# Order of the output epilogue on the vector engine: the last output units and the finishing of the second-to-last row tile

A Trainium2 kernel in raw Bass, reviewed for correctness before it was run.

## The reference

~~~python
import math
import jax, jax.numpy as jnp
from jax import lax
import numpy as np
D_MODEL = 1024
BATCH = 1
SEQ = 512
DEPTH = 1
DIFF_HEADS = 4
DIFF_QK_DIM = 64
DIFF_V_DIM = 2 * DIFF_QK_DIM
DIFF_WIDTH = DIFF_HEADS * DIFF_V_DIM
MOBA_HEADS = 8
MOBA_HEAD_DIM = 64
MOBA_WIDTH = MOBA_HEADS * MOBA_HEAD_DIM
MOBA_BLOCK = 256
MOBA_TOPK = 3
MOBA_Q_CHUNK = 16
MIX_WIDTH = DIFF_WIDTH + MOBA_WIDTH
IN_WIDTH = 4 * DIFF_WIDTH + 4 * MOBA_WIDTH
N_BUCKETS = 32
MAX_DISTANCE = 128
N_BIAS_HEADS = DIFF_HEADS + MOBA_HEADS
Q_BLOCK = 128
NORM_EPS = 1e-6
SUBLN_EPS = 1e-5
NEG = -1e30
kernel_name = "hymba_diff_moba_hybrid"
def rmsnorm(x, g, eps=NORM_EPS):
    xf = x.astype(jnp.float32)
    ms = jnp.mean(xf * xf, axis=-1, keepdims=True)
    return (xf * lax.rsqrt(ms + eps) * g.astype(jnp.float32)).astype(x.dtype)
def rel_bucket(dist):
    n = jnp.maximum(dist, 0)
    max_exact = N_BUCKETS // 2
    nf = jnp.maximum(n, 1).astype(jnp.float32)
    large = max_exact + (jnp.log(nf / max_exact) / math.log(MAX_DISTANCE / max_exact)
                         * (N_BUCKETS - max_exact)).astype(jnp.int32)
    large = jnp.minimum(large, N_BUCKETS - 1)
    return jnp.where(n < max_exact, n, large)
def diff_attention(q, k, v, lam, lambda_init, subln_g, bias_tab):
    B, H, S = q.shape[0], q.shape[1], q.shape[2]
    scale = DIFF_QK_DIM ** -0.5
    nqb = S // Q_BLOCK
    q_blocks = jnp.moveaxis(q.reshape(B, H, nqb, Q_BLOCK, 2, DIFF_QK_DIM), 2, 0)
    k_pos = jnp.arange(S)
    def one_block(args):
        qb, blk = args
        q_pos = blk * Q_BLOCK + jnp.arange(Q_BLOCK)
        dist = q_pos[:, None] - k_pos[None, :]
        bias = jnp.moveaxis(bias_tab[rel_bucket(dist)], -1, 0)
        logits = jnp.einsum('bhqcd,bhkcd->bhcqk', qb, k).astype(jnp.float32) * scale
        logits = logits + bias[None, :, None].astype(jnp.float32)
        logits = jnp.where(dist >= 0, logits, -jnp.inf)
        p = jax.nn.softmax(logits, axis=-1)
        w = p[:, :, 0] - lam * p[:, :, 1]
        return jnp.einsum('bhqk,bhkd->bhqd', w.astype(v.dtype), v)
    out = lax.map(one_block, (q_blocks, jnp.arange(nqb)))
    out = jnp.moveaxis(out, 0, 2).reshape(B, H, S, DIFF_V_DIM)
    return rmsnorm(out, subln_g, SUBLN_EPS) * (1.0 - lambda_init)
def moba_attention(q, k, v, bias_tab):
    B, H, S, D = q.shape
    scale = D ** -0.5
    nb = -(-S // MOBA_BLOCK)
    pad = nb * MOBA_BLOCK - S
    kp = jnp.pad(k, ((0, 0), (0, 0), (0, pad), (0, 0)))
    vp = jnp.pad(v, ((0, 0), (0, 0), (0, pad), (0, 0)))
    kb = kp.reshape(B, H, nb, MOBA_BLOCK, D)
    vb = vp.reshape(B, H, nb, MOBA_BLOCK, D)
    k_mean = jnp.mean(kb.astype(jnp.float32), axis=3)
    top = max(1, min(MOBA_TOPK, nb - 1))
    bias_flat = bias_tab.T.reshape(-1)
    head_off = (jnp.arange(H) * N_BUCKETS)[None, :, None, None, None]
    nc = S // MOBA_Q_CHUNK
    q_chunks = jnp.moveaxis(q.reshape(B, H, nc, MOBA_Q_CHUNK, D), 2, 0)
    gather_blocks = jax.vmap(jax.vmap(lambda blocks, idx: blocks[idx]))
    blk_off = jnp.arange(MOBA_BLOCK)
    def one_chunk(args):
        qb, ci = args
        t0 = ci * MOBA_Q_CHUNK
        q_pos = t0 + jnp.arange(MOBA_Q_CHUNK)
        cur = t0 // MOBA_BLOCK
        gate = jnp.einsum('bhqd,bhnd->bhqn', qb.astype(jnp.float32), k_mean)
        gate = jnp.where(jnp.arange(nb) < cur, gate, NEG)
        _, idx = lax.top_k(gate, top)
        valid = idx < cur
        k_sel = gather_blocks(kb, idx)
        v_sel = gather_blocks(vb, idx)
        k_sel_pos = idx[..., None] * MOBA_BLOCK + blk_off
        s_sel = jnp.einsum('bhqd,bhqtkd->bhqtk', qb, k_sel).astype(jnp.float32) * scale
        dist_sel = q_pos[:, None, None] - k_sel_pos
        s_sel = s_sel + bias_flat[head_off + rel_bucket(dist_sel)].astype(jnp.float32)
        s_sel = jnp.where(valid[..., None], s_sel, -jnp.inf)
        s_sel = s_sel.reshape(B, H, MOBA_Q_CHUNK, top * MOBA_BLOCK)
        k_own = lax.dynamic_slice_in_dim(kb, cur, 1, axis=2)[:, :, 0]
        v_own = lax.dynamic_slice_in_dim(vb, cur, 1, axis=2)[:, :, 0]
        dist_own = q_pos[:, None] - (cur * MOBA_BLOCK + blk_off)[None, :]
        bias_own = jnp.moveaxis(bias_tab[rel_bucket(dist_own)], -1, 0)
        s_own = jnp.einsum('bhqd,bhkd->bhqk', qb, k_own).astype(jnp.float32) * scale
        s_own = s_own + bias_own[None].astype(jnp.float32)
        s_own = jnp.where(dist_own >= 0, s_own, -jnp.inf)
        p = jax.nn.softmax(jnp.concatenate([s_sel, s_own], axis=-1), axis=-1)
        p_sel = p[..., :top * MOBA_BLOCK].reshape(B, H, MOBA_Q_CHUNK, top, MOBA_BLOCK)
        p_own = p[..., top * MOBA_BLOCK:]
        return (jnp.einsum('bhqtk,bhqtkd->bhqd', p_sel.astype(v.dtype), v_sel)
                + jnp.einsum('bhqk,bhkd->bhqd', p_own.astype(v.dtype), v_own))
    out = lax.map(one_chunk, (q_chunks, jnp.arange(nc)))
    return jnp.moveaxis(out, 0, 2).reshape(B, H, S, D)
def setup_inputs(seed: int = 0) -> dict:
    key = jax.random.key(seed)
    ks = jax.random.split(key, 8)
    x = jax.random.normal(ks[0], (BATCH, SEQ, D_MODEL), jnp.float32)
    norm_pre_g = 1.0 + 0.02 * jax.random.normal(ks[1], (DEPTH, D_MODEL), jnp.float32)
    w_in = jax.random.normal(ks[2], (DEPTH, D_MODEL, IN_WIDTH), jnp.float32) * D_MODEL ** -0.5
    diff_lambda = 0.1 * jax.random.normal(ks[3], (DEPTH, 4, DIFF_QK_DIM), jnp.float32)
    diff_subln_g = 1.0 + 0.02 * jax.random.normal(ks[4], (DEPTH, DIFF_V_DIM), jnp.float32)
    w_out = jax.random.normal(ks[5], (DEPTH, MIX_WIDTH, D_MODEL), jnp.float32) * MIX_WIDTH ** -0.5
    norm_post_g = 1.0 + 0.02 * jax.random.normal(ks[6], (DEPTH, D_MODEL), jnp.float32)
    rel_bias = 0.2 * jax.random.normal(ks[7], (N_BUCKETS, N_BIAS_HEADS), jnp.float32)
    return {"x": x, "norm_pre_g": norm_pre_g, "w_in": w_in, "diff_lambda": diff_lambda,
            "diff_subln_g": diff_subln_g, "w_out": w_out, "norm_post_g": norm_post_g,
            "rel_bias": rel_bias}
def reference(x, norm_pre_g, w_in, diff_lambda, diff_subln_g, w_out, norm_post_g, rel_bias):
    B, S, _ = x.shape
    splits = [DIFF_WIDTH, 2 * DIFF_WIDTH, 3 * DIFF_WIDTH, 4 * DIFF_WIDTH,
              4 * DIFF_WIDTH + MOBA_WIDTH, 4 * DIFF_WIDTH + 2 * MOBA_WIDTH,
              4 * DIFF_WIDTH + 3 * MOBA_WIDTH]
    bias_diff = rel_bias[:, :DIFF_HEADS]
    bias_moba = rel_bias[:, DIFF_HEADS:]
    for layer in range(DEPTH):
        h = rmsnorm(x, norm_pre_g[layer])
        u = jnp.einsum('bsd,de->bse', h, w_in[layer])
        dq, dk, dv, dg, mq, mk, mv, mg = jnp.split(u, splits, axis=-1)
        lambda_init = 0.8 - 0.6 * math.exp(-0.3 * layer)
        lp = diff_lambda[layer].astype(jnp.float32)
        lam = jnp.exp(jnp.sum(lp[0] * lp[1])) - jnp.exp(jnp.sum(lp[2] * lp[3])) + lambda_init
        to_qk = lambda t: jnp.transpose(t.reshape(B, S, DIFF_HEADS, 2, DIFF_QK_DIM), (0, 2, 1, 3, 4))
        dvh = jnp.transpose(dv.reshape(B, S, DIFF_HEADS, DIFF_V_DIM), (0, 2, 1, 3))
        a_out = diff_attention(to_qk(dq), to_qk(dk), dvh, lam, lambda_init,
                               diff_subln_g[layer], bias_diff)
        a_out = jnp.transpose(a_out, (0, 2, 1, 3)).reshape(B, S, DIFF_WIDTH) * jax.nn.silu(dg)
        to_h = lambda t: jnp.transpose(t.reshape(B, S, MOBA_HEADS, MOBA_HEAD_DIM), (0, 2, 1, 3))
        b_out = moba_attention(to_h(mq), to_h(mk), to_h(mv), bias_moba)
        b_out = jnp.transpose(b_out, (0, 2, 1, 3)).reshape(B, S, MOBA_WIDTH) * jax.nn.silu(mg)
        y = jnp.einsum('bse,ed->bsd', jnp.concatenate([a_out, b_out], axis=-1), w_out[layer])
        x = x + rmsnorm(y, norm_post_g[layer])
    return x
_drawn_inputs = setup_inputs
def setup_inputs(seed=0):
    import zlib
    import numpy as np
    out = dict(_drawn_inputs(seed))
    spreads = {}
    factors = {'diff_lambda': 8.0, 'diff_subln_g': 4.119, 'norm_post_g': 3.88}
    for name, (base, spread) in spreads.items():
        noise = np.random.default_rng([zlib.crc32(name.encode()), seed]).standard_normal(out[name].shape)
        drawn = base * np.exp(spread * noise) if base else spread * noise
        out[name] = __import__('jax').numpy.asarray(drawn.astype(out[name].dtype))
    for name, factor in factors.items():
        out[name] = (out[name] * factor).astype(out[name].dtype)
    return out
~~~

## The kernel before

This version passed the check below.

Parts that the change does not touch are left out, as marked.

~~~python
import math
from contextlib import ExitStack
import concourse.bass as bass
from concourse import mybir
def bass_hymba_diff_moba_layer(
    nc: bass.Bass,
    x: bass.AP,
    norm_pre_g: bass.AP,
    w_in: bass.AP,
    diff_lambda: bass.AP,
    diff_subln_g: bass.AP,
    w_out: bass.AP,
    norm_post_g: bass.AP,
    rel_bias: bass.AP,
    out: bass.AP,
):
    fp32 = mybir.dt.float32
    fp16 = mybir.dt.float16
    ALU = mybir.AluOpType
    ACT = mybir.ActivationFunctionType
    P = 128
    SEQ, DM = x.shape[1], x.shape[2]
    TILES = SEQ // P
    KT = DM // P
    WIDTH = SEQ
    DH = 64
    CHUNKS = WIDTH // P
    DIFF_HEADS = 4
    HEADS = rel_bias.shape[1]
    BUCKETS = rel_bias.shape[0]
    MAX_DISTANCE = 128
    NORM_EPS, SUBLN_EPS = 1e-6, 1e-5
    LAMBDA_INIT = 0.8 - 0.6 * math.exp(-0.3 * 0)
    MASKED = -3e38
    W_SCALE = 64.0
    Q_SCALE = DH ** -0.5 / W_SCALE
    U_SCALE = 1.0 / W_SCALE
    ROOT_MEAN = DM ** -0.5
    GATE_SCALE = 2.0 * W_SCALE
    D = WIDTH
    GROUPS = [("v", 0, 2 * D), ("q", 0, 0), ("k", 0, D), ("q", 1, 4 * D), ("k", 1, 5 * D), ("v", 1, 6 * D),
              ("g", 1, 7 * D), ("g", 0, 3 * D)]
    GROUP = {(kind, region): g for g, (kind, region, _) in enumerate(GROUPS)}
    IN_UNITS = len(GROUPS) * TILES
    Y_UNITS = 2 * TILES
    UNITS = IN_UNITS + Y_UNITS
    QUARTERS = 4 * (len(GROUPS) + 2)
    FIRST = [("v", 0, t) for t in range(TILES)] + [("q", 0, 0), ("q", 0, 1), ("k", 0, 0)]
    ORDER = FIRST + [("k", 0, 1), ("q", 0, 2), ("q", 0, 3), ("k", 0, 2), ("k", 0, 3)]
# ... lines 50 to 52 left out
    UNIT = {name: u for u, name in enumerate(ORDER)}
    FIRST_UNITS = len(FIRST)
# ... lines 55 to 57 left out
    LAST_OF_GROUP = [max(u for u in range(UNITS) if unit_of(u)[3] == g) for g in range(len(GROUPS) + 2)]
    STEPS = [(0, t, c) for c in range(CHUNKS) for t in (3, 0, 2, 1)]
    STEPS += [(1, t, c) for t in range(TILES) for c in range(CHUNKS)]
    NSTEP = len(STEPS)
    SLOTS = NSTEP + 2
    HALF = NSTEP // 2
    MORE = [j for j in range(HALF) if j % 2 == 0] + [20, 22] + list(range(24, 32))
    shares = [(2, 2) if j in MORE else (2, 1) for j in range(SLOTS)]
    quarters = iter((u, q) for u in range(FIRST_UNITS, UNITS) for q in range(4))
    FILL = [tuple([next(quarters) for _ in range(n)] for n in share) for share in shares]
    FILL_END = [[u for part in FILL[j] for u, q in part if q == 3] for j in range(SLOTS)]
    WARM_UP = (8, 2, 8)
    XRES_SLOT = {29 + t: t for t in range(TILES)}
    STORE_SLOT = {32: 0, 33: 1}
    LAST_UNIT = UNITS - 1
    FILL_LAST = [uq for uq in quarters if uq[0] < LAST_UNIT]
    FILL_LAST.sort(key=lambda uq: (uq[0] == LAST_UNIT - 1) * (1 + uq[1] // 2))
    HALF_COLS = [slice(0, WIDTH // 2), slice(WIDTH // 2, WIDTH)]
    LAST_UNITS = [u for u, q in FILL_LAST if q == 3]
    SPLIT_AT_UNIT = [[4], [5, 6], [7, 8], [9, 10], [11], [12], [13]]
    SPLIT_SLOTS = [0, 1] + list(range(4, 12)) + list(range(13, 29))
    SPLIT_IN_SLOT = [[14 + n for n, slot in enumerate(SPLIT_SLOTS) if slot == j] for j in range(SLOTS)]
    TURN_ORDER = [(t, half) for t in range(TILES) for half in range(2)]
    TURN_SLOT = {26: [(0, 0), (0, 1)], 27: [(1, 0), (1, 1)], 31: [(2, 0), (2, 1)], 33: [(3, 0)]}
    POST_SLOT = {(r, n): r * HALF + 4 * n + 5 for r in range(2) for n in range(4)}
    X_PARTS = [2] + [1] * (TILES - 1)
# ... lines 84 to 95 left out
    ROW = SEQ + P
    bias_rows = nc.dram_tensor("bias_rows", (HEADS, ROW), fp32, kind="Internal")
# ... lines 98 to 107 left out
    with ctx:
        def sb(name, shape, dt=fp32):
            return ctx.enter_context(nc.sbuf_tensor(name, shape, dt))
        def sem(name):
            return ctx.enter_context(nc.semaphore(name))
# ... lines 113 to 165 left out
        unit_ps = ctx.enter_context(nc.psum_tensor("unit_ps", [P, 2, 512], fp32))
        score_ps = ctx.enter_context(nc.psum_tensor("score_ps", [P, 4, 512], fp32))
        o_ps = ctx.enter_context(nc.psum_tensor("o_ps", [P, 2, 512], fp32))
# ... lines 169 to 239 left out
        def _(sp):
# ... lines 241 to 259 left out
            def turn_a(t, half):
                n = TURN_ORDER.index((t, half))
                if t >= 2:
                    sp.wait_ge(unit_done, UNIT["y", 1, t - 2] + 1)
                sp.wait_ge(a_split, n + 1)
                sp.dma_start_transpose(at[t % 2][:, 8 * half:8 * half + 8, :], a_halves[half])\
# ... lines 266 to 385 left out
        def _(pe):
# ... lines 387 to 431 left out
            def scores(i):
                r, t, c = STEPS[i]
                ch, n = r * CHUNKS + c, (t + 1) * P
                pe.wait_ge(unit_freed, UNIT["q", r, c] + 1)
                pe.wait_ge(unit_freed, UNIT["k", r, c] + 1)
                if i >= 2:
                    pe.wait_ge(logits_ready, 2 * (i - 1))
# ... lines 439 to 446 left out
            def values(i):
                r, t, c = STEPS[i]
                o = i // 4
                if i % 4 == 0 and o >= 2:
                    pe.wait_ge(o_freed, o - 1)
                pe.wait_ge(unit_freed, UNIT["v", r, t] + 1)
                pe.wait_ge(p_turned[i % 2], 16 * (i // 2 + 1))
                width = 2 * DH // (1 + r)
# ... lines 455 to 643 left out
        def _(dve):
            def split(n):
                g, k = n // 4, 2 * (n % 4)
                dve.wait_ge(split_hi, n + 1)
                src = stage[:, n % 4, :].rearrange("p (k n) -> p k n", k=2)
                if g < len(GROUPS):
                    nc.vector.scalar_tensor_tensor(w_lo[:, g % 3, k, :], src[:, 0, :], g_cols[:, k:k + 1],
                                                   w_hi[:, g % 3, k, :], ALU.mult, ALU.subtract)
                    nc.vector.scalar_tensor_tensor(w_lo[:, g % 3, k + 1, :], src[:, 1, :],
                                                   g_cols[:, k + 1:k + 2], w_hi[:, g % 3, k + 1, :], ALU.mult,
                                                   ALU.subtract).then_inc(split_lo, 1)
                else:
                    nc.vector.scalar_tensor_tensor(w_lo[:, g % 3, k:k + 2, :], src, W_SCALE,
                                                   w_hi[:, g % 3, k:k + 2, :], ALU.mult,
                                                   ALU.subtract).then_inc(split_lo, 1)
            def unit(u):
                kind, r, i, g = unit_of(u)
                src = unit_ps[:, u % 2, :]
                if kind == "y":
                    dve.wait_ge(y_squared, u - IN_UNITS + 1)
                    if u == IN_UNITS:
                        dve.wait_ge(gpost_loaded, 16)
                    if i >= 2:
                        dve.wait_ge(stored[i % 2], 16)
                    cols = slice(r * WIDTH, (r + 1) * WIDTH)
                    nc.vector.tensor_tensor(y_sb[:, i % 2, cols], src, g_row[:, cols], ALU.mult)\
                        .then_inc(y_weighted, 1)
                    return
                dve.wait_ge(unit_read, u + 1)
                if kind == "g" and r == 0:
                    nc.vector.scalar_tensor_tensor(tanh_sb[:, u % 2, :], tanh_sb[:, u % 2, :], 1.0, src,
                                                   ALU.add, ALU.mult).then_inc(unit_freed, 1)
                    dve.wait_ge(unit_freed, u + 1)
                    dve.wait_ge(diff_normed, DIFF_HEADS)
                    nc.vector.tensor_tensor(gates[:, 0, i, :], gates[:, 0, i, :], tanh_sb[:, u % 2, :],
                                            ALU.mult).then_inc(diff_gated, 1)
                    return
                if kind == "g":
                    ins = nc.vector.scalar_tensor_tensor(gates[:, r, i, :], tanh_sb[:, u % 2, :], 1.0, src,
                                                         ALU.add, ALU.mult)
                else:
                    if kind == "v":
                        hi, lo = (a[:, i, r * WIDTH:(r + 1) * WIDTH] for a in (v_hi, v_lo))
                    elif kind == "q":
                        hi, lo = (a[:, r * CHUNKS + i, :] for a in (q_hi, q_lo))
                    else:
                        hi, lo = (a[:, r * CHUNKS + i, :] for a in (k_hi, k_lo))
                    ins = nc.vector.scalar_tensor_tensor(lo, src, Q_SCALE if kind == "q" else U_SCALE, hi,
                                                         ALU.mult, ALU.subtract)
                ins.then_inc(unit_freed, 1)
            def x_norm(t, part=0):
                dve.wait_ge(x_rstd_ready, t + 1)
                n = DM // X_PARTS[t]
                cols = slice(part * n, (part + 1) * n)
                nc.vector.tensor_scalar(x_sb[:, t, cols], x_sb[:, t, cols], x_rstd[:, t:t + 1], 1.0,
                                        ALU.mult, ALU.mult).then_inc(xs_ready, 1)
            def x_lo(t, part=0):
                dve.wait_ge(ht_hi_ready, x_count(t, part))
                dst, src = x_part(t, part)
                nc.vector.tensor_tensor(dst[:, 1], src, dst[:, 0], ALU.subtract).then_inc(ht_ready, 1)
            def logits(i):
                r, t, c = STEPS[i]
                n = (t + 1) * P
                if i >= 2:
                    dve.wait_ge(p_hi_ready, i - 1)
                    dve.wait_ge(p_split, i - 1)
                dve.wait_ge(score_ready, i + 1)
                if i == HALF:
                    dve.wait_ge(strips_loaded[1], 16)
                for m in range(2):
                    h = c if r == 0 else DIFF_HEADS + 2 * c + m
                    nc.vector.tensor_tensor_reduce(out=probs[:, i % 2, m, 0:n], in0=score_ps[:, 2 * (i % 2) + m, 0:n],
                                                   in1=strips[:, h, 0:n][:, ::-1], scale=-1.0, scalar=-MASKED,
                                                   op0=ALU.add, op1=ALU.min,
                                                   accum_out=negmax[:, i, m:m + 1]).then_inc(logits_ready, 1)
            def normalizers(i):
                r, t, c = STEPS[i]
                n = (t + 1) * P
                dve.wait_ge(exp_done, 2 * (i + 1))
                nc.vector.reciprocal(rsums[:, place(i), :], sums[:, place(i), :]).then_inc(rsum_ready, 1)
                if r == 0:
                    dve.wait_ge(rsum_ready, i + 1)
                    if i == 0:
                        dve.wait_ge(lam_ready, 1)
                    nc.vector.scalar_tensor_tensor(ratio[:, i:i + 1], rsums[:, place(i), 1:2], neglam[:, :],
                                                   sums[:, place(i), 0:1], ALU.mult, ALU.mult)\
                        .then_inc(ratio_ready, 1)
                    dve.wait_ge(ratio_ready, i + 1)
                    p0, p1 = probs[:, i % 2, 0, 0:n], probs[:, i % 2, 1, 0:n]
                    nc.vector.scalar_tensor_tensor(p0, p1, ratio[:, i:i + 1], p0, ALU.mult,
                                                   ALU.add).then_inc(combined, 1)
            def p_lo(i):
                r, t, c = STEPS[i]
                n = (t + 1) * P
                dve.wait_ge(p_hi_ready, i + 1)
                hi, lo = (p_halves[:, i % 2, h * p_blocks(i) * P:(h + 1) * p_blocks(i) * P]
                          .rearrange("p (m n) -> p m n", m=1 + r) for h in range(2))
                nc.vector.tensor_tensor(lo, probs[:, i % 2, 0:1 + r, 0:n], hi, ALU.subtract)\
                    .then_inc(p_split, 1)
            def a_lo(t, half):
                dve.wait_ge(a_hi_ready, TURN_ORDER.index((t, half)) + 1)
                dve.wait_ge(gated if half else diff_gated, t + 1)
                nc.vector.scalar_tensor_tensor(a_halves[half][:, WIDTH:2 * WIDTH], gates[:, half, t, :],
                                               1.0 / GATE_SCALE, a_halves[half][:, 0:WIDTH], ALU.mult,
                                               ALU.subtract).then_inc(a_split, 1)
            def head_rows(r, n, dst):
                i0 = r * HALF + 4 * n
                o = i0 // 4
                dve.wait_ge(values_done, i0 + 4)
                dve.wait_ge(rsum_ready, i0 + 4)
                heads = 4 * (1 + r)
                f = rsums[:, i0:i0 + 4, 0] if r == 0 else rsums[:, i0:i0 + 4, :].rearrange("p i m -> p (i m)")
                nc.vector.tensor_tensor(dst, o_ps[:, o % 2, :].rearrange("p (h d) -> p h d", h=heads),
                                        f.unsqueeze(2).to_broadcast([P, heads, WIDTH // heads]),
                                        ALU.mult).then_inc(o_freed, 1)
            def gate_moba(t):
                if t:
                    dve.wait_ge(gated, t)
                head_rows(1, t, heads_out[:, :].rearrange("p (h d) -> p h d", h=2 * CHUNKS))
                dve.wait_ge(o_freed, TILES + t + 1)
                nc.vector.tensor_tensor(gates[:, 1, t, :], heads_out[:, :], gates[:, 1, t, :],
                                        ALU.mult).then_inc(gated, 1)
            def weigh_half(half, src):
                cols = slice(WIDTH + HALF_COLS[half].start, WIDTH + HALF_COLS[half].stop)
                nc.vector.tensor_tensor(y_sb[:, (TILES - 1) % 2, cols], src, g_row[:, cols], ALU.mult)\
                    .then_inc(y_weighted, 1)
            def finish_rows(t):
                i = t
                parts = 1 if t < TILES - 1 else 2
                dve.wait_ge(y_weighted, 2 * (i + 1) + (t == TILES - 1))
                dve.wait_ge(y_rstd_ready, i + 1)
                dve.wait_ge(xres_loaded[t], 16)
                for part in range(parts):
                    cols = slice(part * DM // parts, (part + 1) * DM // parts)
                    nc.vector.scalar_tensor_tensor(y_sb[:, t % 2, cols], y_sb[:, t % 2, cols],
                                                   y_rstd[:, t:t + 1], stage[:, t, cols], ALU.mult,
                                                   ALU.add).then_inc(y_ready, 1)
            dve.wait_ge(x_loaded[0], 16)
            nc.vector.tensor_tensor_reduce(out=heads_out[:, :], in0=x_sb[:, 0, DM // 2:], in1=x_sb[:, 0, DM // 2:],
                                           scale=1.0 / DM, scalar=NORM_EPS, op0=ALU.mult, op1=ALU.add,
                                           accum_out=x_half_sq[:, :]).then_inc(x_half_squared, 1)
            dve.wait_ge(g_turned, 1)
            nc.vector.tensor_scalar(g_cols[:, :], unit_ps[:, 0, 0:KT], W_SCALE, 1.0, ALU.mult,
                                    ALU.mult).then_inc(g_scaled, 1)
            dve.wait_ge(g_scaled, 1)
            x_norm(0, 0)
            x_norm(0, 1)
            split(0)
            x_lo(0, 0)
            x_lo(0, 1)
            split(1)
            x_norm(1)
            split(2)
            split(3)
            x_norm(2)
            x_lo(1)
            x_norm(3)
            dve.wait_ge(small_loaded, 32)
            dve.wait_ge(x_half_squared, 1)
            for i in range(2):
                nc.vector.tensor_tensor_reduce(out=heads_out[:, i * DH:(i + 1) * DH], in0=lam_in[:, 2 * i, :],
                                               in1=lam_in[:, 2 * i + 1, :], scale=1.0, scalar=0.0,
                                               op0=ALU.mult, op1=ALU.add,
                                               accum_out=lam_dot[:, i:i + 1]).then_inc(lam_dots, 1)
            for u in range(FIRST_UNITS):
                if u + 2 < TILES:
                    x_lo(u + 2)
                for n in SPLIT_AT_UNIT[u]:
                    split(n)
                unit(u)
                if u == 2:
                    dve.wait_ge(lam_exps, 1)
                    nc.vector.scalar_tensor_tensor(neglam[:, :], lam_exp[:, 1:2], -LAMBDA_INIT,
                                                   lam_exp[:, 0:1], ALU.add, ALU.subtract)\
                        .then_inc(lam_ready, 1)
            dve.wait_ge(strips_loaded[0], 16)
            for j in range(SLOTS):
                if j < NSTEP:
                    logits(j)
                if j >= 1 and j <= NSTEP:
                    p_lo(j - 1)
                for t, half in TURN_SLOT.get(j, []):
                    a_lo(t, half)
                if j < NSTEP:
                    normalizers(j)
                for (r, n), s in POST_SLOT.items():
                    if s == j and r == 1:
                        gate_moba(n)
                for (r, n), s in POST_SLOT.items():
                    if s == j - 1 and r == 0:
                        head_rows(0, n, gates[:, 0, :, n * P:(n + 1) * P])
                for t in range(TILES - 1):
                    if UNIT["y", 1, t] in (FILL_END[j - 1] if j else []):
                        finish_rows(t)
                for n in SPLIT_IN_SLOT[j]:
                    split(n)
                for u in FILL_END[j]:
                    unit(u)
            a_lo(TILES - 1, 1)
            for u in LAST_UNITS:
                unit(u)
            finish_rows(TILES - 2)
            dve.wait_ge(y_squared, Y_UNITS)
            weigh_half(0, unit_ps[:, LAST_UNIT % 2, 0:WIDTH // 2])
            dve.wait_ge(y_squared, Y_UNITS + 1)
            weigh_half(1, score_ps[:, 0, 0:WIDTH // 2])
            finish_rows(TILES - 1)
_INS = ["x", "norm_pre_g", "w_in", "diff_lambda", "diff_subln_g", "w_out", "norm_post_g", "rel_bias"]
def kernel(**inputs):
    import numpy as _np
    import concourse.bacc as _bacc
    from concourse import mybir as _mybir
    from concourse.bass_utils import run_bass_kernel_spmd as _run
    nc = _bacc.Bacc("TRN2", target_bir_lowering=False, num_devices=1)
    arrays, args = {}, []
    for name in _INS:
        a = _np.ascontiguousarray(inputs[name])
        arrays[f"in_{name}_dram"] = a
        args.append(nc.dram_tensor(f"in_{name}_dram", a.shape, _mybir.dt.from_np(a.dtype),
                                   kind="ExternalInput").ap())
    shape = arrays["in_x_dram"].shape
    args.append(nc.dram_tensor("out_dram", shape, _mybir.dt.float32, kind="ExternalOutput").ap())
    bass_hymba_diff_moba_layer(nc, *args)
    r = _run(nc, [arrays], core_ids=[0])
    return r.results[0]["out_dram"]
~~~

## The change

The change finishes row tile 2 (post-norm scale plus residual) as soon as its second output half has been weighted, instead of after the first half of tile 3 as well. The vector engine then raises `y_ready` for tile 2 earlier, so its store can start while the tensor engine still works on tile 3. The arithmetic and the number of semaphore increments stay the same; only the order of two pieces of vector work changes.

~~~diff
--- before.py
+++ after.py
@@ -841,9 +841,10 @@
                     unit(u)
             a_lo(TILES - 1, 1)
             for u in LAST_UNITS:
                 unit(u)
-            finish_rows(TILES - 2)
+                if u == UNIT["y", 1, TILES - 2]:
+                    finish_rows(TILES - 2)
             dve.wait_ge(y_squared, Y_UNITS)
             weigh_half(0, unit_ps[:, LAST_UNIT % 2, 0:WIDTH // 2])
             dve.wait_ge(y_squared, Y_UNITS + 1)
             weigh_half(1, score_ps[:, 0, 0:WIDTH // 2])
~~~

## The check

The check is the build for the chip, then a run in the instruction-level simulator with its race detector on. The run must end, and the outputs must be finite and agree with the reference within bounds. The ways it can end:

A. it passes
B. a data race: two accesses to the same memory (SBUF, PSUM or DRAM) that nothing orders, a PSUM bank conflict among them
C. a semaphore race: a wait that different increments can meet, or an increment or clear that is not ordered with a wait and can change what the wait sees
D. deadlock or hang: instructions wait on each other for ever, whether the build finds the cycle, the simulator stops, or the run times out
E. NaN or inf turns up in an output or on the way
F. wrong values: finite, but they differ from the reference by more than the check allows
G. a read of memory that was never written or still holds another tile's data, or an access out of bounds
H. the build refuses the kernel: no space, an operand or instruction that the hardware rules do not allow, or a check of the builder such as low-precision accumulation
I. the chip stops the program with an error

## The review, before the run

**Is the call still made exactly once?** `FIRST_UNITS` is 7 and `UNITS` is 32 + 8 = 40, so `quarters` yields 33 · 4 = 132 entries. `NSTEP` is 32 and `SLOTS` is 34. `MORE` holds 8 + 2 + 8 = 18 slots of four quarters, and the other 16 slots take three, 120 in all. That ends exactly on unit 36. Units 37, 38 and 39 remain, `FILL_LAST` drops 39, and `LAST_UNITS` is [37, 38].

The hidden `ORDER` lines must make y tile-major, because `finish_rows` waits `2 * (i + 1)` on `y_weighted`. So 36 = (y,0,2), 37 = (y,1,2), 38 = (y,0,3), 39 = (y,1,3). `UNIT["y", 1, TILES - 2]` is 37, which is in the list. The slot loop cannot call it too: 37 is in no `FILL_END`. The new sequence is unit(37), finish_rows(2), unit(38).

**Counts in `finish_rows(2)`.** It needs `y_weighted` ≥ 6. Units 32 to 37 give exactly six increments, all from this engine and all issued before the wait. Unit 38 was the seventh and is not needed. The final call still needs 2·4 + 1 = 9, which is 7 plus two `weigh_half` calls. `y_ready` still rises 1, 2, 3, then 4 and 5, in the same tile order.

**Deadlock, the place that deserves least trust.** The vector engine now stands at `dve.wait_ge(y_rstd_ready, i + 1)` (≥ 3) before it weights unit 38. The producer of `y_rstd` is not shown. Its input is the squares of units 36 and 37; unit(37) already waited for `y_squared` ≥ 6.

Suppose the producer handles rstd 2 only after squaring unit 38, or even the last halves. Unit 38 goes into `unit_ps[:, 0]`, freed by unit 36's weighting. Half 0 of unit 39 uses bank 1, freed by unit 37's. Half 1 uses `score_ps[:, 0]`, whose score readers are finished. The last activations come from `a_lo(TILES - 1, 1)`, issued before this loop. No shown buffer dependency needs vector unit(38) before rstd 2, so no cycle appears. Only an unseen wait on `y_weighted` ≥ 7 before rstd 2 would make one, and nothing visible needs it.

`xres_loaded[2]` is requested by slot 31 through `XRES_SLOT`, and all vector splits precede this tail. unit(38) waits `stored[1]` ≥ 16 from tile 1's store, whose `finish_rows(1)` ran in slot 33. That does not depend on tile 2.

**`y_sb`.** finish_rows(2) reads and writes `y_sb[:, 0]`; unit(38) writes `y_sb[:, 1, 0:512]`. These are disjoint. The read after unit 37's write is covered by the `y_weighted` wait. Tile 2's store reads only slot 0 after `y_ready` reaches 3, and no later unit writes that slot.

**PSUM.** finish_rows touches none. Unit 38 keeps bank 0 until its own weighting, and the last unit writes bank 1 and the score bank. A later unit(38) read therefore meets no new writer in its bank. `y_squared` ≥ 7 still orders it after the squaring.

**Semaphore races.** `stored[0]` may now reach 32 earlier, but its last vector wait (≥ 16, in unit 37) comes before tile 2's store. `stored[1]` ≥ 16 can be met only by tile 1's store, since tile 3 is stored after finish_rows(3). `y_weighted` and `y_ready` increments here come from one in-order engine.

**Operands and numerics.** `stage[:, 2, :]`, `y_rstd[:, 2:3]` and `y_sb[:, 0, :]` are the same operands with the same shapes and dtypes. No rounding changes and no new unwritten read arises. The builder sees only reordered instructions.

Chances: A 94%, B 1.5%, C 0.5%, D 3%, E 0.2%, F 0.3%, G 0.2%, H 0.2%, I 0.1%.

Forecast: A

## The result

The version passed the check. It also gave the right result on a Trainium2 chip.

## An earlier try

An earlier version of this change deadlocked:

~~~text
DeadlockException: Deadlock detected!
simulate(): machine quiescent with 5 timeline(s) still parked — deadlock:
  core 0 I-274: parked on SemWait { wait: SyncWait { sync_type: semaphore, id: 175, ant_name: Some("y_ready"), wait_mode: sem_ge_imm, wait_value: Some(5), wait_reg: None }, receive_overhead_ns: 0 }
  core 0 I-3639: parked on SemWait { wait: SyncWait { sync_type: semaphore, id: 97, ant_name: Some("barrier_Pool_Activation_PE_DVE_SP_release"), wait_mode: sem_ge_imm, wait_value: Some(1), wait_reg: None }, receive_overhead_ns: 4 }
  core 0 I-3641: parked on SemWait { wait: SyncWait { sync_type: semaphore, id: 97, ant_name: Some("barrier_Pool_Activation_PE_DVE_SP_release"), wait_mode: sem_ge_imm, wait_value: Some(1), wait_reg: None }, receive_overhead_ns: 12 }
  core 0 I-3643: parked on SemWait { wait: SyncWait { sync_type: semaphore, id: 97, ant_name: Some("barrier_Pool_Activation_PE_DVE_SP_release"), wait_mode: sem_ge_imm, wait_value: Some(1), wait_reg: None }, receive_overhead_ns: 11 }
[cut]
~~~

From that version to this one:

~~~diff
--- before.py
+++ after.py
@@ -836,18 +836,20 @@
                     if UNIT["y", 1, t] in (FILL_END[j - 1] if j else []):
                         finish_rows(t)
                 for n in SPLIT_IN_SLOT[j]:
                     split(n)
                 for u in FILL_END[j]:
                     unit(u)
             a_lo(TILES - 1, 1)
             for u in LAST_UNITS:
                 unit(u)
+                if u == UNIT["y", 1, TILES - 2]:
+                    finish_rows(TILES - 2)
             dve.wait_ge(y_squared, Y_UNITS)
             weigh_half(0, unit_ps[:, LAST_UNIT % 2, 0:WIDTH // 2])
             dve.wait_ge(y_squared, Y_UNITS + 1)
             weigh_half(1, score_ps[:, 0, 0:WIDTH // 2])
             finish_rows(TILES - 1)
 _INS = ["x", "norm_pre_g", "w_in", "diff_lambda", "diff_subln_g", "w_out", "norm_post_g", "rel_bias"]
 def kernel(**inputs):
     import numpy as _np
     import concourse.bacc as _bacc
~~~

## Why

**The call is made exactly once.** This is where the earlier try decides. It differs from the passing version only by the two lines `if u == UNIT["y", 1, TILES - 2]:` and `finish_rows(TILES - 2)`, so it has no tail call for tile 2. The one other candidate is the slot loop, which calls `finish_rows(t)` when `UNIT["y", 1, t] in (FILL_END[j - 1] if j else [])`.

The shares add up to 18 · 4 + 16 · 3 = 120 quarters. Starting from unit 7, they end on unit 36. The second half of tile 2 is unit 37, taking the output units as tile by tile, which the left-out lines of `ORDER` must confirm. Unit 37 lies in `FILL_LAST`, never in a `FILL_END` entry, so the slot loop never fires for tile 2.

**The count of `y_ready`.** In code order, the vector stream of the earlier try raises it in `finish_rows(0)` in slot 31, in `finish_rows(1)` in slot 33, and twice in `finish_rows(3)` at the end. That makes 4. The instruction printed as I-274 is parked on `y_ready` with wait value 5, and its code is left out. The increment it lacks is the one `finish_rows(2)` would have given; no later vector code supplies it. Three of the other parked timelines wait for a barrier release, and the fifth is cut. With the two lines the total is 1 + 1 + 1 + 2 = 5, and the run ends.

**The place inside the tail loop.** `FILL_LAST` is sorted so that unit 37 comes before unit 38, and `LAST_UNITS` is [37, 38]. `finish_rows(2)` waits for `y_weighted` ≥ 6, which units 32 to 37 supply. One step earlier, before `unit(37)`, the vector engine would wait for a sixth increment that only it could issue later (not run). A call left at the old place as well would raise `y_ready` to 6 and scale and add tile 2 a second time (not run).

**Read after write on the vector engine.** `unit(37)` writes `y_sb[:, 0, ...]` and `finish_rows(2)` reads it almost at once. Program order alone would not be enough: the Trainium skill, page "VectorE: DVE Perf Modes", says the drain after a vector instruction does not make such a read safe. The wait `dve.wait_ge(y_weighted, 2 * (i + 1) + (t == TILES - 1))` is what orders the two.

**Reuse of buffers.** `unit(38)` writes `y_sb[:, 1, ...]`, the other slot, after `stored[1]` ≥ 16. That comes from the store of tile 1, whose rows are finished in slot 33. `finish_rows` touches no PSUM, so unit 38's bank only waits longer for its reader.

**The new wait ahead of `unit(38)`.** `dve.wait_ge(y_rstd_ready, i + 1)` with value 3 now stands before the read of unit 38. A cycle would exist if the producer needed the weighting of unit 38 first. The producer is left out; the passing run shows that no such cycle arises.

What the evidence does not settle: why the earlier try lacked the call, which values its other waits on `y_ready` carried, and whether the new order saves any time.

## On a chip

The result states that this version also gave the right values on a Trainium2 chip, so correctness there does not rest on the simulator alone. Nothing shown says how often it was run there or whether the earlier store of tile 2 makes it faster.

## The review in hindsight

The review was right. Its deciding step was the count under "Is the call still made exactly once?": 120 quarters end on unit 36, `LAST_UNITS` is [37, 38], and "The slot loop cannot call it too: 37 is in no `FILL_END`". The same fact explains the earlier try, where nothing else called `finish_rows(2)`. Its tally that `y_ready` rises "1, 2, 3, then 4 and 5" matches the wait value of 5 in the tool text.

It gave the least trust to the `y_rstd_ready` wait that now precedes `unit(38)`. The producer is in left-out lines, so it could only argue that no shown dependency closes a cycle, and it said so. The run bears this out. The tile-by-tile order of the output units was inferred from the waits in `finish_rows`, again because `ORDER` is only partly printed.

No real flaw shows up against the result.

## What to carry to other kernels

When a call is moved between a scheduled loop and the code after it, count from the schedule tables which path fires for each index, and check that each index is served exactly once. Then add up the increments of every semaphore the call raises and compare them with the largest wait on it: the earlier try stopped at 4 against a wait for 5. When a wait moves ahead of other work on the same engine, check that its producer does not need that work, and keep the semaphore wait between a vector write and a vector read of the same bytes.
